# Two-layer transformer trunk with compressed, sliding-window and latent attention, gated output

A Trainium2 kernel in Tile, and a series of changes to it. Each change is traced through the code, then its result is given.

For each of two layers the kernel projects 1024 normalised tokens on TensorE, using float16 high and low parts of both operands, and runs attention units through `score`, `turn` and `values` with lags of two and four in `run`. While the `swa` units and then the `cmp`, `slc` and `win` units run, a generator (`second`, then `gate_path`) feeds later projections into the same loop. ScalarE does the exponentials and high parts, VectorE the low parts, reductions and scalings, GpSimd some additions and powers, and every DMA is issued on `nc.sync`. Tiles come from one SBUF pool and one PSUM pool by tag; tile dependences order the engines, and a tag's slot passes to the next tile once all accesses of the old one are done. `last_phase` overlaps latent attention with the gate, the output product, the residual and the next layer's normalisation.

## The inputs

The reference program's inputs, by name, type and shape:

~~~text
x: float32 [1, 1024, 1024]
w_in: float32 [2, 1024, 2732]
w_out: float32 [2, 1024, 1024]
norm_pre: float32 [2, 1024]
norm_post: float32 [2, 1024]
cmp_pos: float32 [2, 2, 32, 64]
cmp_w1: float32 [2, 2, 2048, 128]
cmp_w2: float32 [2, 2, 128, 64]
mla_q_norm: float32 [2, 256]
mla_w_uq: float32 [2, 256, 384]
mla_kv_norm: float32 [2, 128]
mla_w_ukv: float32 [2, 128, 512]
swa_sinks: float32 [2, 8]
rel_bias: float32 [12, 32]
~~~

## The kernel

This version passes the check below.

~~~python
import math
from contextlib import ExitStack
import numpy as np
import concourse.bass as bass
import concourse.tile as tile
from concourse import mybir
from concourse._compat import with_exitstack
from concourse.masks import make_identity
F16 = mybir.dt.float16
F32 = mybir.dt.float32
AF = mybir.ActivationFunctionType
OP = mybir.AluOpType
T = 1024
D = 1024
DEPTH = 2
NT = T // 128
KT = D // 128
EPS = 1e-6
SW = 256.0
SQ = 16.0
SP = 256.0
SM = 16.0
SEVAC = SQ / SW
ALPHA = 0.125 / (SQ * SQ)
ALPHA_B = 96.0 ** -0.5 / (SQ * SQ)
OSCALE = 1.0 / (SP * SQ)
NC_CMP = T // 16 - 1
MASKED = -1e30 / ALPHA
L_A = 1151
L_W = 255
L_C = 383
L_M = 126
O_A = 0
O_W = O_A + L_A
O_C = O_W + L_W
O_M = O_C + L_C
L_ALL = O_M + 16 * L_M
def t5_bucket(dist):
    dist = np.maximum(dist, 0)
    large = 16 + (np.log(np.maximum(dist, 1).astype(np.float32) / np.float32(16))
                  / np.float32(math.log(512 / 16)) * np.float32(16)).astype(np.int32)
    return np.where(dist < 16, dist, np.minimum(large, 31))
def bucket_rows():
    d_a = 1023 - np.arange(L_A)
    d_w = 639 - np.arange(L_W)
    d_c = 255 - np.arange(L_C)
    b, m = np.meshgrid(np.arange(16), np.arange(L_M), indexing="ij")
    d_m = (16 * (63 - m) + b - 31).reshape(-1)
    rows = np.zeros((33, L_ALL), np.float32)
    col = 0
    for d, ok in ((d_a, d_a >= 0), (d_w, d_w < 512), (d_c, (d_c >= 0) & (d_c < 128)), (d_m, d_m >= 0)):
        r = np.where(ok, t5_bucket(d), 32)
        rows[r, col + np.arange(d.size)] = 1.0
        col += d.size
    return rows
def rope_rows():
    half = 16
    inv = np.float32(10000.0) ** (-np.arange(half, dtype=np.float32) / np.float32(half))
    ang = (np.arange(T, dtype=np.float32)[:, None] * inv[None, :]).astype(np.float32)
    c = np.cos(ang.astype(np.float64)).astype(np.float32).T * np.float32(SEVAC)
    s = np.sin(ang.astype(np.float64)).astype(np.float32).T * np.float32(SEVAC)
    r = np.stack([np.tile(np.concatenate([c, c]), (4, 1)), np.tile(np.concatenate([-s, s]), (4, 1))], axis=1)
    return r.reshape(128, 2, 2, 512).transpose(2, 0, 1, 3)
def causal_strip():
    p = np.arange(128)[:, None]
    c = np.arange(128)[None, :]
    return np.where(p - c >= 0, 0.0, -1e30 / ALPHA_B).astype(np.float32)
def row_mask():
    return (np.arange(128) >= 31).astype(np.float32).reshape(128, 1)
@with_exitstack
def trunk(ctx, tc, a, out):
    nc = tc.nc
    pool = ctx.enter_context(tc.tile_pool(name="sb", bufs=1))
    psum = ctx.enter_context(tc.tile_pool(name="ps", bufs=1, space=bass.MemoryType.PSUM))
    uid = [0]
    def sb(shape, dtype, tag, bufs=1):
        uid[0] += 1
        return pool.tile(shape, dtype, tag=tag, name=f"{tag}_{uid[0]}", bufs=bufs)
    def view(base, off, shape, dtype):
        size = math.prod(shape[1:])
        v = base[:shape[0], off:off + (size if dtype == F32 else size // 2)]
        if dtype != F32:
            v = v.bitcast(dtype)
        if len(shape) > 2:
            names = "abcd"[:len(shape) - 1]
            v = v.rearrange(f"p ({' '.join(names)}) -> p {' '.join(names)}", **dict(zip(names, shape[1:])))
        return v
    BUFS = {"S": 3, "T": 2, "O": 1, "J": 2}
    def ps(tag):
        uid[0] += 1
        return psum.tile([128, 512], F32, tag=tag, name=f"ps{tag}_{uid[0]}", bufs=BUFS[tag])
    def split(src, scale, hi, lo):
        nc.scalar.activation(hi, src, AF.Copy, scale=scale)
        nc.vector.scalar_tensor_tensor(lo, src, scale, hi, op0=OP.mult, op1=OP.subtract)
    def dma(o, i):
        nc.sync.dma_start(o, i)
    class Ring:
        def __init__(self, base, off, size, slot=1):
            self.base, self.off, self.size, self.slot, self.at, self.live = base, off, size, slot, 0, []
        def take(self, shape, dtype):
            n = math.prod(shape[1:])
            n = n if dtype == F32 else n // 2
            if self.at + n > self.size:
                self.at = 0
            assert all(b <= self.at or a >= self.at + n for a, b in self.live)
            self.live.append((self.at, self.at + n))
            at = self.off + self.at
            self.at += -(-n // self.slot) * self.slot
            return view(self.base, at, shape, dtype)
        def done(self):
            self.live.pop(0)
    arena = sb([128, 7168], F32, "arena")
    HL = ((0, 0), (0, 1), (1, 0))
    ident = sb([128, 128], F32, "ident")
    make_identity(nc, ident)
    half_neg = sb([128, 8], F32, "halfneg")
    nc.vector.memset(half_neg, -0.5)
    cstrip = sb([128, 128], F32, "cstrip")
    rmask = sb([128, 1], F32, "rmask")
    zero = sb([128, 1], F32, "zero")
    nc.vector.memset(zero, 0.0)
    rows_d = nc.dram_tensor("bias_rows", (12, L_ALL), F32, kind="Internal").ap()
    rep_a = nc.dram_tensor("bias_rows_a", (4, 128, O_C), F32, kind="Internal").ap()
    rep_c = nc.dram_tensor("bias_rows_c", (8, 128, L_C), F32, kind="Internal").ap()
    z_d = nc.dram_tensor("gate_rows", (T, D), F32, kind="Internal").ap()
    x1_d = nc.dram_tensor("x_mid", (T, D), F32, kind="Internal").ap()
    def turn_by_dma(o, i):
        nc.sync.dma_start_transpose(o, i)
    def rstd_of(dst, ss, scale, n):
        nc.vector.tensor_scalar(dst, ss, scale, EPS, op0=OP.mult, op1=OP.add)
        nc.gpsimd.tensor_tensor(dst, dst, half_neg[:, :n], op=OP.pow)
    def row_bc(src, l, n):
        return bass.AP(tensor=src.tensor, offset=src.offset + l * n, ap=[[0, 128], [1, n]])
    def rows_ap(h, off, ap):
        return bass.AP(tensor=rows_d.tensor, offset=rows_d.offset + h * L_ALL + off, ap=ap)
    def strip_ap(r, h, off, n):
        pitch = r.shape[2]
        return bass.AP(tensor=r.tensor, offset=r.offset + h * 128 * pitch + off + 127, ap=[[pitch - 1, 128], [1, n]])
    plan = []
    for l in range(DEPTH):
        plan += [(l, g, h) for g in (10, 0, 12, 13, 1, 11, 4, 5, 3, 2, 6, 7, 8, 9, 20, 21, 22, 23) for h in range(2)]
    loaded = {}
    pending = list(plan)
    SIZE = {10: 8 * 204, 11: 1536}
    def load_next():
        if not pending:
            return
        l, g, h = pending.pop(0)
        n = SIZE.get(g, 2048) // 2
        ws = sb([128, T], F32, "ringS", 3)
        if g < 10:
            src = a["w_in"][l, g]
        elif g == 10:
            src = a["w_v"][l]
        elif g == 11:
            src = a["w_up"][l]
        elif g < 20:
            src = a["cmp_w1"][l, g - 12]
        else:
            src = a["w_out"][l, :, (g - 20) * 2048:(g - 19) * 2048]
        dma(ws[:, :n], src[:, h * n:(h + 1) * n])
        loaded[l, g, h] = ws
    def split_half(l, g, h, hi, lo):
        n = SIZE.get(g, 2048) // 2
        ws = loaded.pop((l, g, h))
        split(ws[:, :n], SW, hi[:, h * n:(h + 1) * n], lo[:, h * n:(h + 1) * n])
    def split_into(l, g, hi, lo):
        for h in range(2):
            split_half(l, g, h, hi, lo)
            load_next()
    def bias_setup():
        relT = sb([33, 12], F32, "relT")
        nc.vector.memset(relT[32:33, :], MASKED)
        dma(relT[:32, :], a["relT"])
        nc.vector.tensor_scalar(relT[:32, :], relT[:32, :], 1.0 / ALPHA, None, op0=OP.mult)
        for c0 in range(0, L_ALL, 1024):
            n = min(1024, L_ALL - c0)
            oh = arena[:33, 2048 + c0 % 2048:2048 + c0 % 2048 + T]
            dma(oh[:, :n], a["buckets"][:, c0:c0 + n])
            rw = arena[:12, 4096 + c0 % 2048:4096 + c0 % 2048 + T]
            for s in range(0, n, 512):
                m = min(512, n - s)
                p = ps("S")
                nc.tensor.matmul(p[:12, :m], relT, oh[:, s:s + m], start=True, stop=True)
                nc.scalar.activation(rw[:, s:s + m], p[:12, :m], AF.Copy)
            dma(rows_d[:, c0:c0 + n], rw[:, :n])
        for h in range(4):
            dma(rep_a[h], rows_ap(h, 0, [[0, 128], [1, O_C]]))
        for h in range(8):
            dma(rep_c[h], rows_ap(4 + h, O_C, [[0, 128], [1, L_C]]))
    def normed(hT, xt, xn, gpre, t, hl=None):
        ss = sb([128, 1], F32, "ss", 3)
        nc.scalar.activation(xn, xt, AF.Square, accum_out=ss)
        rs = sb([128, 1], F32, "rs", 3)
        rstd_of(rs, ss, 1.0 / D, 1)
        nc.vector.scalar_tensor_tensor(xn, xt, rs, gpre, op0=OP.mult, op1=OP.mult)
        if hl is not None:
            split(xn, 1.0, hl[:, 0], hl[:, 1])
            for i in range(2):
                turn_by_dma(hT[:, i, :, t * 128:(t + 1) * 128], hl[:, i])
            return
        for h in range(2):
            p = ps("T")
            for k in range(4):
                c = (4 * h + k) * 128
                nc.tensor.transpose(p[:, k * 128:(k + 1) * 128], xn[:, c:c + 128], ident)
            split(p.rearrange("p (k t) -> p k t", k=4), 1.0, hT[:, 0, 4 * h:4 * h + 4, t * 128:(t + 1) * 128],
                  hT[:, 1, 4 * h:4 * h + 4, t * 128:(t + 1) * 128])
    def first_norm(hT):
        r = sb([128, 4128], F32, "R16")
        gpre = view(arena, 0, [128, D], F32)
        for t in range(NT):
            xt = view(r, 1024 * (t % 4), [128, D], F32)
            dma(xt, a["x"][t * 128:(t + 1) * 128, :])
            if t == 0:
                dma(gpre, row_bc(a["norm_pre"], 0, D))
            if t in (1, 2, 3):
                load_next()
            normed(hT, xt, sb([128, D], F32, ("x", "tmp")[t % 2]), gpre, t)
    class Layer:
        pass
    def project(L, wh, sub, c, p):
        w = wh.rearrange("p s (k c) -> p s k c", k=KT)
        for k in range(KT):
            for i, (x, y) in enumerate(HL):
                nc.tensor.matmul(p, w[:, x, k, sub * 128:(sub + 1) * 128], L.hT[:, y, k, c * 512:(c + 1) * 512],
                                 start=(k == 0 and i == 0), stop=(k == KT - 1 and i == 2))
    def by_token(L, wh, width, t, p):
        w = wh.rearrange("p s (k c) -> p s k c", k=KT)
        for k in range(KT):
            for i, (x, y) in enumerate(((0, 0), (1, 0), (0, 1))):
                nc.tensor.matmul(p, L.hT[:, y, k, t * 128:(t + 1) * 128], w[:, x, k, :width],
                                 start=(k == 0 and i == 0), stop=(k == KT - 1 and i == 2))
    def split_w(l, g, base=None):
        n = SIZE.get(g, 2048)
        wh = view(sb([128, 2048], F32, "W", 2) if base is None else base, 0, [128, 2, n], F16)
        split_into(l, g, wh[:, 0], wh[:, 1])
        return wh
    def parts_of(L, p, scale=SEVAC):
        L.ntmp += 1
        t = view(L.sz, 512 * (L.ntmp % 2), [128, 2, 512], F16)
        split(p, scale, t[:, 0], t[:, 1])
        return t
    def all_parts(L, p, c):
        if c == 0:
            L.npair += 1
            L.pair = view(L.sz if L.npair % 2 else sb([128, D], F32, "x"), 0, [128, 2, T], F16)
        cs = slice(c * 512, (c + 1) * 512)
        split(p, SEVAC, L.pair[:, 0, cs], L.pair[:, 1, cs])
        return L.pair if c else None
    def stack(L, p, dst, h, c):
        t = all_parts(L, p, c)
        if t is not None:
            dma(dst[0:64, h], t[:64, 0])
            dma(dst[64:128, h], t[:64, 1])
            dma(dst[64:128, h + 1], t[64:, 0])
            dma(dst[0:64, h + 1], t[64:, 1])
    def rope_table(c):
        t = view(sb([128, D], F32, "x"), 0, [128, 2, 512], F32)
        dma(t, a["rope"][c])
        return t
    def turned(u, us, v, vs, table):
        t = view(sb([128, D], F32, "tmp"), 0, [128, 2, 512], F32)[us]
        nc.vector.tensor_tensor(t[:, 0], u[us], table[us, 0], op=OP.mult)
        nc.vector.tensor_tensor(t[:, 1], v[vs], table[vs, 1], op=OP.mult)
        nc.vector.tensor_tensor(t[:, 0], t[:, 0], t[:, 1], op=OP.add)
        return t[:, 0]
    def latent_tile(L, p, n, xn):
        ss = sb([128, 1], F32, "ss", 3)
        nc.scalar.activation(xn, p, AF.Square, scale=1.0 / SW, accum_out=ss)
        rs = sb([128, 1], F32, "rs", 3)
        rstd_of(rs, ss, 1.0 / n, 1)
        nc.vector.tensor_scalar(xn, p, rs, 1.0 / SW, op0=OP.mult, op1=OP.mult)
    def gained(ps_, g, hi, lo):
        nc.scalar.activation(hi, ps_, AF.Copy, scale=g)
        nc.vector.scalar_tensor_tensor(lo, ps_, g, hi, op0=OP.mult, op1=OP.subtract)
    def compress(L, l, w0):
        xs = [view(L.r, 1040 * s, [128, 2, 16, 65], F16) for s in range(2)]
        pe = sb([128, 2, 16], F32, "pe")
        dma(pe, a["cmp_pos"][l])
        for s in range(2):
            split(pe[:, s], SQ, xs[s][:, 0, :, 64], xs[s][:, 1, :, 64])
        for c in range(2):
            p = ps("J")
            project(L, w0, 1, c, p)
            for s in range(2):
                v = p[64 * s:64 * s + 64].rearrange("p (c j o) -> p o j c", j=8, o=2)
                for o in range(2):
                    dst = xs[s][64 * o:64 * o + 64, :, :8, 32 * c:32 * c + 32]
                    split(v[:, o], SEVAC, dst[:, 0], dst[:, 1])
        return xs
    def compress_hidden(L, l, xs):
        hid = L.hid = sb([128, 2, 64], F32, "hid")
        nc.vector.memset(hid, 0.0)
        hb = sb([128, 2], F32, "hb")
        w2 = L.w2 = sb([128, 192], F32, "w2")
        dma(w2, a["cmp_w2"][l])
        for s in range(2):
            nc.vector.tensor_copy(xs[s][:, :, 8:, 0:64], xs[s][:, :, :8, 1:65])
            w1 = split_w(l, 12 + s, arena[:, 2048 * (s + 1):2048 * (s + 2)])
            p = ps("J")
            for j in range(16):
                for i, (x, y) in enumerate(HL):
                    nc.tensor.matmul(p[:, :65], w1[:, x, j * 128:(j + 1) * 128], xs[s][:, y, j, :],
                                     start=(j == 0 and i == 0), stop=(j == 15 and i == 2))
            nc.vector.tensor_scalar(hb[:, s:s + 1], p[:, 64:65], 1.0 / (SW * SQ), None, op0=OP.mult)
            nc.scalar.activation(hid[:, s, :NC_CMP], p[:, :NC_CMP], AF.Silu, bias=hb[:, s:s + 1], scale=1.0 / (SW * SQ))
    def compressed(L):
        hid, w2 = L.hid, L.w2
        L.KM = sb([128, 2, 64], F16, "KM")
        L.VM = sb([128, 2, 2, 64], F16, "VM")
        nc.vector.memset(L.VM, 0.0)
        p = ps("T")
        nc.tensor.matmul(p[:, :64], w2[:, :128], hid[:, 0], start=True, stop=True)
        split(p[:, :64], SQ, L.KM[:, 0], L.KM[:, 1])
        for half in range(2):
            nc.tensor.matmul(p[64 * half:64 * half + 64, 128:192], hid[:, 1], w2[:, 128:], start=True, stop=True)
        for half in range(2):
            r = slice(64 * half, 64 * half + 64)
            split(p[r, 128:192], SQ, L.VM[r, half, 0], L.VM[r, half, 1])
    def first(L, l, wv):
        L.ntmp = L.npair = 0
        L.sz = sb([128, D], F32, "sz", 2)
        r = L.r = sb([128, 4128], F32, "R16")
        L.ckv = view(r, 0, [128, 2, T], F16)
        L.nrm = view(r, 1024, [128, 2, 2, 512], F16)
        L.up = view(r, 2080, [128, 2, 1536], F16)
        L.xn = [view(r, 3616 + 256 * i, [128, 256], F32) for i in range(2)]
        L.V = sb([128, 2, NT, 192], F16, "V")
        L.G = sb([128, NT, 12], F32, "G")
        for t in range(NT):
            p = ps("J")
            by_token(L, wv, 204, t, p[:, :204])
            split(p[:, :192], SEVAC, L.V[:, 0, t], L.V[:, 1, t])
            nc.vector.tensor_copy(L.G[:, t], p[:, 192:204])
        w0 = split_w(l, 0)
        xs = compress(L, l, w0)
        L.KA = sb([128, 2, 2, T], F16, "KA")
        for c in range(2):
            cs = slice(c * 512, (c + 1) * 512)
            p = ps("J")
            project(L, w0, 0, c, p)
            t = all_parts(L, p, c)
        for w in range(2):
            for half in range(2):
                dma(L.KA[half * 64:half * 64 + 64, w], t[w * 64:w * 64 + 64])
        compress_hidden(L, l, xs)
        nc.scalar.activation(L.G, L.G, AF.Sigmoid, scale=1.0 / SW)
        for h in range(4):
            nc.vector.tensor_mul(L.G[:, 0, 3 * h:3 * h + 1], L.G[:, 0, 3 * h:3 * h + 1], rmask)
        L.stC = view(arena, 0, [128, 8, 256], F32)
        for h in range(8):
            dma(L.stC[:, h], strip_ap(rep_c, h, 0, 256))
        L.nsink = sb([128, 8], F32, "nsink")
        dma(L.nsink, row_bc(a["sinks"], l, 8))
        nc.vector.tensor_scalar(L.nsink, L.nsink, -1.0, None, op0=OP.mult)
        L.gcols = sb([128, 3], F32, "gcols")
        dma(L.gcols, a["lat_norm"][l])
        L.w1 = split_w(l, 1)
        L.KC = sb([128, 2, T], F16, "KC")
        L.KB = sb([96, 4, 2, T], F16, "KB")
        for c in range(2):
            cs = slice(c * 512, (c + 1) * 512)
            table = rope_table(c)
            p = ps("J")
            project(L, L.w1, 0, c, p)
            split(p[:64], SEVAC, L.KC[:64, 0, cs], L.KC[:64, 1, cs])
            v = turned(p, slice(64, 96), p, slice(96, 128), table)
            split(v, 1.0, L.KB[64:96, 0, 0, cs], L.KB[64:96, 0, 1, cs])
        dma(L.KC[64:], L.KC[:64])
        for h in range(1, 4):
            dma(L.KB[64:96, h], L.KB[64:96, 0])
        split_into(l, 11, L.up[:, 0], L.up[:, 1])
        w4 = split_w(l, 4)
        L.QC = sb([128, 8, T], F16, "QC")
        for s in range(2):
            for c in range(2):
                p = ps("J")
                project(L, w4, s, c, p)
                stack(L, p, L.QC, 2 * s, c)
            if s == 0:
                compressed(L)
    def second(L, l):
        up = L.up
        w1 = L.w1.rearrange("p s (k c) -> p s k c", k=KT)[:, :, :, 128:]
        for c in range(2):
            pt = ps("T")
            for t in range(4):
                p = ps("J")
                tok = slice((4 * c + t) * 128, (4 * c + t + 1) * 128)
                for k in range(KT):
                    for i, (x, y) in enumerate(((0, 0), (1, 0), (0, 1))):
                        nc.tensor.matmul(p[:, :128], L.hT[:, y, k, tok], w1[:, x, k],
                                         start=(k == 0 and i == 0), stop=(k == KT - 1 and i == 2))
                xn = L.xn[t % 2][:, :128]
                latent_tile(L, p[:, :128], 128, xn)
                nc.tensor.transpose(pt[:, t * 128:(t + 1) * 128], xn, ident)
                yield 1.4
            cs = slice(c * 512, (c + 1) * 512)
            gained(pt, L.gcols[:, 2:3], L.ckv[:, 0, cs], L.ckv[:, 1, cs])
        w5 = split_w(l, 5)
        for s in range(2):
            for c in range(2):
                p = ps("J")
                project(L, w5, s, c, p)
                stack(L, p, L.QC, 4 + 2 * s, c)
                yield 5.2
        for i in range(2):
            for c in range(2):
                cs = slice(c * 512, (c + 1) * 512)
                p = ps("J")
                for k, (x, y) in enumerate(HL):
                    nc.tensor.matmul(p, up[:, x, 1024 + i * 128:1024 + (i + 1) * 128], L.ckv[:, y, cs],
                                     start=(k == 0), stop=(k == 2))
                t = all_parts(L, p, c)
                yield 0.7
            for w in range(2):
                dma(L.KB[:64, 2 * i + w], t[w * 64:w * 64 + 64])
        L.VB = sb([128, 2, NT, 256], F16, "VB")
        for t in range(NT):
            p = ps("J")
            for k, (x, y) in enumerate(HL):
                nc.tensor.matmul(p[:, :256], L.ckv[:, y, t * 128:(t + 1) * 128], up[:, x, 1280:1536],
                                 start=(k == 0), stop=(k == 2))
            split(p[:, :256], SEVAC, L.VB[:, 0, t], L.VB[:, 1, t])
            yield 0.4
        w3 = split_w(l, 3)
        L.QB = sb([96, 4, 2, T], F16, "QB")
        nrm = L.nrm
        for c in range(2):
            cs = slice(c * 512, (c + 1) * 512)
            for t in range(4):
                p = ps("J")
                by_token(L, w3, 256, 4 * c + t, p[:, :256])
                latent_tile(L, p[:, :256], 256, L.xn[t % 2])
                pt = ps("T")
                for k in range(2):
                    nc.tensor.transpose(pt[:, k * 128:(k + 1) * 128], L.xn[t % 2][:, k * 128:(k + 1) * 128], ident)
                for k in range(2):
                    gained(pt[:, k * 128:(k + 1) * 128], L.gcols[:, k:k + 1],
                           nrm[:, 0, k, t * 128:(t + 1) * 128], nrm[:, 1, k, t * 128:(t + 1) * 128])
                yield 2.8
            def group(g):
                p = ps("J")
                for k in range(2):
                    for i, (x, y) in enumerate(HL):
                        nc.tensor.matmul(p, up[:, x, k * 512 + g * 128:k * 512 + (g + 1) * 128], nrm[:, y, k],
                                         start=(k == 0 and i == 0), stop=(k == 1 and i == 2))
                return p
            for g in range(2):
                t = parts_of(L, group(g))
                for w in range(2):
                    dma(L.QB[:64, 2 * g + w, :, cs], t[w * 64:w * 64 + 64])
                yield 1.3
            table = rope_table(c)
            t = parts_of(L, turned(group(2), slice(0, 128), group(3), slice(0, 128), table), 1.0)
            for h in range(4):
                dma(L.QB[64:96, h, :, cs], t[32 * h:32 * h + 32])
            yield 2.6
        w2 = split_w(l, 2)
        L.QA = sb([128, 4, T], F16, "QA")
        for s in range(2):
            for c in range(2):
                p = ps("J")
                project(L, w2, s, c, p)
                stack(L, p, L.QA, 2 * s, c)
                yield 5.2
    def gate_path(L, l):
        zs = sb([128, D], F32, "sz", 2)
        w = split_w(l, 6)
        for g in range(6, 10):
            nxt = split_w(l, g + 1) if g < 9 else None
            for t in range(NT if g < 9 else 2):
                gate_columns(L, w, g, t, zs)
                yield 2.6
            w, L.wz = nxt, w
        L.zs = zs
    def gate_columns(L, w, g, t, zs):
        q = t // 2
        zt = view(zs, q % 2 * 512, [128, 2, 256], F32)
        p = ps("J")
        by_token(L, w, 256, t, p[:, :256])
        nc.scalar.activation(zt[:, t % 2], p[:, :256], AF.Copy, scale=1.0 / SW)
        if t % 2:
            dma(z_d[q * 256:(q + 1) * 256, (g - 6) * 256:(g - 5) * 256].rearrange("(t p) c -> p t c", p=128), zt)
    def ttr(o, i0, i1, alpha, init, acc):
        nc.vector.tensor_tensor_reduce(o, i0, i1, -alpha, init, OP.add, OP.min, acc)
    def expo(b, mx, sm):
        nc.scalar.activation(b, b, AF.Exp, bias=mx, scale=-1.0, accum_out=sm)
    BIGF = 3.0e38
    def own(q, h, n, qt):
        return q[:, h:h + n, qt * 128:(qt + 1) * 128].bitcast(F32)
    class Unit:
        def __init__(self, L, kind, qt, h, group, last, rings):
            self.rings = rings
            self.by_dma = len(rings) > 2 and qt >= BY_DMA[kind]
            self.L, self.kind, self.qt, self.h, self.group, self.last = L, kind, qt, h, group, last
            nk = 128 * (qt + 1)
            self.weight = {"slc": nk, "win": min(nk, 640), "cmp": 200, "swa": min(2 * nk, 512), "mla": nk}[kind] + 200
        def score(u):
            L, qt, kind, g = u.L, u.qt, u.kind, u.group
            if "mx" not in g:
                g["mx"] = sb([128, 8], F32, "mx", 4)
                g["sm"] = sb([128, 6], F32, "sm", 4)
            mx, sm = g["mx"], g["sm"]
            qs = slice(qt * 128, (qt + 1) * 128)
            u.pv = []
            if kind == "cmp":
                if "cm" not in g["tile"]:
                    cm = g["tile"]["cm"] = view(L.r, 3072 + 256 * (qt % 2), [128, 4, 64], F32)
                    for i in range(8):
                        dma(cm[i * 16:(i + 1) * 16, :, :NC_CMP],
                            rows_ap(0, O_M + 63 - 8 * qt - i, [[L_M, 16], [L_ALL, 4], [1, NC_CMP]]))
                cm = g["tile"]["cm"]
                b = u.b = u.rings[0].take([128, 128], F32)
                p = ps("S")
                for j in range(2):
                    h = u.h + j
                    r = slice(j * 64, j * 64 + 64)
                    for s in range(2):
                        nc.tensor.matmul(p[:, r], L.QA[:, h, qs], L.KM[:, s], start=(s == 0), stop=(s == 1))
                    ttr(b[:, r], p[:, r], cm[:, h], ALPHA, BIGF, mx[:, 3 * j:3 * j + 1])
                    expo(b[:, r], mx[:, 3 * j:3 * j + 1], sm[:, 3 * j:3 * j + 1])
                    u.pv.append((0, 3 * j, L.VM[:, j]))
                return
            if kind == "swa":
                k0 = max(0, qt - 1)
                nk = 128 * (qt + 1 - k0)
                p = ps("S")
                b = u.b = u.rings[0].take([128, 2 * nk], F32)
                for j in range(2):
                    h = u.h + j
                    col = h % 4
                    r = slice(j * nk, j * nk + nk)
                    for s in range(2):
                        nc.tensor.matmul(p[:, r], L.QC[:, h, qs], L.KC[:, s, k0 * 128:k0 * 128 + nk],
                                         start=(s == 0), stop=(s == 1))
                    ttr(b[:, r], p[:, r], L.stC[:, h, 256 - nk:], ALPHA, L.nsink[:, h:h + 1], mx[:, col:col + 1])
                    expo(b[:, r], mx[:, col:col + 1], sm[:, col:col + 1])
                    for i in range(nk // 128):
                        u.pv.append((len(u.pv), col, L.V[:, :, k0 + i, 128:192]))
                return
            h = u.h
            runs = [(max(0, qt - 3), qt + 1)]
            if qt > 3:
                runs.append((0 if kind != "win" else qt - 4, qt - 3))
            if kind == "mla":
                alpha, col, mid = ALPHA_B, h, 4 + h
                pairs = [(L.QB[:, h, x, qs], L.KB[:, h, y]) for x, y in HL]
            else:
                w = 0 if kind == "slc" else 1
                alpha, col, mid = ALPHA, 3 * (h % 2) + 1 + w, 6 + h % 2
                pairs = [(L.QA[:, h, qs], L.KA[:, w, s]) for s in range(2)]
            todo = []
            c = 0
            b = u.b = u.rings[0].take([128, sum(128 * (k1 - k0) for k0, k1 in runs)], F32)
            for k0, k1 in runs:
                n = 128 * (k1 - k0)
                p = ps("S")
                for i, (q, k) in enumerate(pairs):
                    nc.tensor.matmul(p[:, :n], q, k[:, k0 * 128:k1 * 128], start=(i == 0), stop=(i == len(pairs) - 1))
                if kind == "mla":
                    f = n if k1 <= qt else n - 128
                    cut = [(0, f, zero.to_broadcast([128, f]))] * (f > 0)
                    cut += [(f, 128, cstrip)] * (f < n)
                elif k1 > qt:
                    cut = [(0, n, L.stA[:, h, 768 - n:])]
                elif kind == "win":
                    cut = [(0, 128, L.stA[:, h, :128])]
                else:
                    f = n - 128
                    cut = [(0, f, L.stA[:, h, 128:129].to_broadcast([128, f]))] * (f > 0)
                    cut += [(f, 128, L.stA[:, h, 128:256])]
                for o, m, strip in cut:
                    todo.append((c + o, m, p[:, o:o + m], strip))
                for k in range(k0, k1):
                    v = L.VB[:, :, k, h * 64:(h + 1) * 64] if kind == "mla" else L.V[:, :, k, w * 64:(w + 1) * 64]
                    u.pv.append((len(u.pv), col, v))
                c += n
            init = BIGF
            for i, (o, m, src, strip) in enumerate(todo):
                acc = mx[:, col:col + 1] if i == len(todo) - 1 else mx[:, mid:mid + 1]
                ttr(b[:, o:o + m], src, strip, alpha, init, acc)
                init = acc
            expo(b[:, :c], mx[:, col:col + 1], sm[:, col:col + 1])
        def turn(u):
            n = u.b.shape[1] // 128
            u.pt = u.rings[1].take([128, 2, n, 128], F16)
            if u.by_dma:
                hl = view(u.rings[2](u), 0, [128, 2, 128 * n], F16)
                split(u.b, SP, hl[:, 0], hl[:, 1])
                turn_by_dma(u.pt.rearrange("p s k q -> p (s k) q"), hl.rearrange("p s k -> p (s k)"))
                u.rings[0].done()
                return
            for g in range(0, n, 4):
                m = min(4, n - g)
                p = ps("T")
                for i in range(m):
                    nc.tensor.transpose(p[:, i * 128:(i + 1) * 128], u.b[:, (g + i) * 128:(g + i + 1) * 128], ident)
                split(p[:, :m * 128].rearrange("p (k t) -> p k t", k=m), SP, u.pt[:, 0, g:g + m], u.pt[:, 1, g:g + m])
            u.rings[0].done()
        def values(u):
            g = u.group
            if "O" not in g:
                g["O"] = ps("O")
            last = {key: n for n, (_, key, _) in enumerate(u.pv)}
            seen = set()
            for n, (i, key, v) in enumerate(u.pv):
                for j, (x, y) in enumerate(HL):
                    nc.tensor.matmul(g["O"][:, key * 64:(key + 1) * 64], u.pt[:, x, i, :], v[:, y],
                                     start=(key not in seen and j == 0), stop=(last[key] == n and j == 2))
                seen.add(key)
            u.rings[1].done()
            if u.last:
                getattr(u, "end_" + u.last)()
        def end_swa(u):
            L, g = u.L, u.group
            h0 = u.h // 4 * 4
            sm, mx = g["sm"][:, :4], g["mx"][:, :4]
            e = sb([128, 4], F32, "es", 2)
            nc.vector.tensor_sub(e, mx, L.nsink[:, h0:h0 + 4])
            nc.scalar.activation(e, e, AF.Exp)
            nc.vector.tensor_add(sm, sm, e)
            rc = sb([128, 6], F32, "rc", 3)
            nc.vector.reciprocal(rc[:, :4], sm)
            nc.vector.tensor_scalar(rc[:, :4], rc[:, :4], OSCALE, None, op0=OP.mult)
            nc.vector.tensor_tensor(own(L.QC, h0, 4, u.qt), g["O"][:, :256].rearrange("p (k d) -> p k d", d=64),
                                    rc[:, :4].unsqueeze(2).to_broadcast([128, 4, 64]), op=OP.mult)
        def end_win(u):
            L, g = u.L, u.group
            h0 = u.h // 2 * 2
            rc = sb([128, 6], F32, "rc", 3)
            nc.vector.reciprocal(rc, g["sm"])
            nc.vector.scalar_tensor_tensor(rc, rc, OSCALE, L.G[:, u.qt, 3 * h0:3 * h0 + 6], op0=OP.mult, op1=OP.mult)
            t = sb([128, D], F32, "tmp")[:, :384]
            tv = t.rearrange("p (h b d) -> p h b d", h=2, b=3)
            nc.vector.tensor_tensor(t.rearrange("p (k d) -> p k d", d=64),
                                    g["O"][:, :384].rearrange("p (k d) -> p k d", d=64),
                                    rc.unsqueeze(2).to_broadcast([128, 6, 64]), op=OP.mult)
            nc.gpsimd.tensor_tensor(tv[:, :, 0], tv[:, :, 0], tv[:, :, 1], op=OP.add)
            nc.gpsimd.tensor_tensor(own(L.QA, h0, 2, u.qt), tv[:, :, 0], tv[:, :, 2], op=OP.add)
        def end_mla(u):
            L, g, qt = u.L, u.group, u.qt
            sz = g["sz"]
            rc = sb([128, 6], F32, "rc", 3)
            nc.vector.reciprocal(rc[:, :4], g["sm"][:, :4])
            nc.vector.tensor_scalar(rc[:, :4], rc[:, :4], OSCALE, None, op0=OP.mult)
            for h in range(4):
                s = sz[:, 256 + h * 64:256 + (h + 1) * 64]
                nc.vector.scalar_tensor_tensor(s, g["O"][:, h * 64:(h + 1) * 64], rc[:, h:h + 1], s,
                                               op0=OP.mult, op1=OP.mult)
    BY_DMA = {"cmp": NT, "slc": 3, "win": 3, "swa": 1, "mla": 0}
    def run(units, filler, total, lag_t, lag_v):
        whole = sum(u.weight for u in units) or 1
        done = spent = 0.0
        more = True
        n = len(units)
        for i in range(n + lag_v):
            if i < n:
                units[i].score()
                done += units[i].weight
            if 0 <= i - lag_t < n:
                units[i - lag_t].turn()
            if 0 <= i - lag_v < n:
                units[i - lag_v].values()
            while more and spent < total * done / whole:
                w = next(filler, None)
                more = w is not None
                spent += w or 0
        for _ in filler:
            pass
    def swa_units(L):
        r = []
        part = sb([128, D], F32, "sz", 2)
        def hl(u):
            return part[:, 256 * (u.h % 4):256 * (u.h % 4) + 512]
        rings = Ring(arena, 2048, 2560), Ring(arena, 4608, 2560), hl
        for hg in (0, 4):
            for qt in range(NT):
                g = {}
                r.append(Unit(L, "swa", qt, hg, g, None, rings))
                r.append(Unit(L, "swa", qt, hg + 2, g, "swa", rings))
        return r
    def nsa_units(L):
        r = []
        part = sb([128, D], F32, "sz", 2)
        part2 = sb([128, D], F32, "KC")
        def hl(u):
            return part if u.kind == "slc" else part2
        rings = Ring(arena, 0, 3584), Ring(arena, 3584, 3584), hl
        for qt in range(NT):
            tile = {}
            for h in (0, 2):
                g = {"tile": tile}
                r.append(Unit(L, "cmp", qt, h, g, None, rings))
                for j in range(2):
                    r.append(Unit(L, "slc", qt, h + j, g, None, rings))
                    r.append(Unit(L, "win", qt, h + j, g, "win" if j else None, rings))
        return r
    def third(L, l):
        L.r = sb([128, 4128], F32, "R16")
        L.stA = view(L.r, 0, [128, 4, 768], F32)
        for i in range(2):
            nc.vector.memset(view(L.r, 3072 + 256 * i, [128, 4, 64], F32)[:, :, 63:], MASKED)
        for h in range(4):
            dma(L.stA[:, h, :128], strip_ap(rep_a, h, O_W, 128))
            dma(L.stA[:, h, 128:], strip_ap(rep_a, h, O_A + 384, 640))
    AHEAD = 2
    ZDONE = NT - 3
    def last_phase(L, l, x_src, x_dst):
        mts = [view(arena, 1024, [128, 2, KT, 128], F16), sb([128, 2, KT, 128], F16, "V")]
        hT = None
        if l + 1 < DEPTH:
            gpre = view(arena, 0, [128, D], F32)
            dma(gpre, row_bc(a["norm_pre"], l + 1, D))
        r = sb([128, 4128], F32, "R16")
        wo = [view(r, 2048 * i, [128, 2, 2, D], F16) for i in range(2)]
        gpost = sb([128, D], F32, "KC")
        dma(gpost, row_bc(a["norm_post"], l, D))
        def weights():
            halves = [(l, 20 + i, h) for i in range(4) for h in range(2)] + [(l + 1, 10, h) for h in range(2)]
            for n, (li, g, h) in enumerate(halves):
                if li == l:
                    if n == 2 * len(wo):
                        wo.append(view(sb([128, 2048], F32, "W", 2), 0, [128, 2, 2, D], F16))
                    w = wo[g - 20].rearrange("p s k c -> p s (k c)")
                elif li < DEPTH:
                    if h == 0:
                        nxt["wv"] = view(sb([128, 2048], F32, "KA"), 0, [128, 2, SIZE[10]], F16)
                    w = nxt["wv"]
                if li < DEPTH:
                    split_half(li, g, h, w[:, 0], w[:, 1])
                if n in (5, 8):
                    nxt["hl", n == 8] = view(sb([128, T], F32, "ringS", 3), 0, [128, 2, D], F16)
                else:
                    load_next()
                yield
        nxt = {}
        rings = Ring(arena, 2048, 3072, T), Ring(arena, 5120, 2048, T)
        turn_at, values_at = 1, 2
        if l + 1 == DEPTH:
            turn_at, values_at = 1, 4
            rings = rings[0], Ring(arena, 5120, 2048)
        tiles = [{} for _ in range(NT)]
        units = []
        def room(qt):
            if l + 1 < DEPTH or qt < 2:
                return rings
            if "room" not in nxt:
                spare = sb([128, 8192], F32, "HT")
                def hl(u):
                    return spare[:, 4096 + 2048 * (u.h % 2):]
                nxt["room"] = Ring(spare, 0, 4096, T), hl
            return (rings[0],) + nxt["room"]
        n = 4 * NT
        def gate(qt):
            sz = tiles[qt]["sz"] = sb([128, D], F32, "sz", 2)
            dma(sz, z_d[qt * 128:(qt + 1) * 128, :])
            nc.scalar.activation(sz, sz, AF.Silu)
            for c, q, h in ((0, L.QA, 4), (512, L.QC, 8)):
                s = sz[:, c:c + 64 * h].rearrange("p (k d) -> p k d", d=64)
                nc.gpsimd.tensor_tensor(s, s, own(q, 0, h, qt), op=OP.mult)
        def mixed(qt):
            g = tiles[qt]
            hl = nxt["hl", 0]
            split(g["sz"], SM, hl[:, 0], hl[:, 1])
            g["mt"] = mts[qt % 2]
            turn_by_dma(g["mt"].rearrange("p s k q -> p (s k) q"), hl.rearrange("p s k -> p (s k)"))
        def product(qt, q):
            g = tiles[qt]
            h = q // 2
            cs = slice(h * 512, (h + 1) * 512)
            if q == 0:
                g["y"] = sb([128, D], F32, "tmp")
                g["ss"] = sb([128, 2], F32, "ssy", 3)
                g["x"] = sb([128, D], F32, "x")
                dma(g["x"], x_src[qt * 128:(qt + 1) * 128, :])
            if q % 2 == 0:
                g["p"] = ps("J")
            p = g["p"]
            for k in range(4 * (q % 2), 4 * (q % 2) + 4):
                for i, (x, w) in enumerate(HL):
                    nc.tensor.matmul(p, g["mt"][:, x, k], wo[k // 2][:, w, k % 2, cs],
                                     start=(k == 0 and i == 0), stop=(k == KT - 1 and i == 2))
            if q % 2:
                y = g["y"][:, cs]
                nc.vector.tensor_tensor(y, p, gpost[:, cs], op=OP.mult)
                nc.scalar.activation(p, p, AF.Square, scale=D ** -0.5, accum_out=g["ss"][:, h:h + 1])
        def outcome(qt):
            g = tiles[qt]
            xt, y, ss = g["x"], g["y"], g["ss"]
            rs = sb([128, 1], F32, "rs", 3)
            nc.vector.tensor_scalar(rs, ss[:, 0:1], ss[:, 1:2], EPS * (SM * SW) ** 2, op0=OP.add, op1=OP.add)
            nc.gpsimd.tensor_tensor(rs, rs, half_neg[:, :1], op=OP.pow)
            nc.vector.scalar_tensor_tensor(xt, y, rs, xt, op0=OP.mult, op1=OP.add)
            dma(x_dst[qt * 128:(qt + 1) * 128, :], xt)
            if hT is not None:
                normed(hT, xt, y, gpre, qt, nxt["hl", 1])
        prep = weights()
        gate(0)
        for i in range(n + values_at + AHEAD + 5):
            if i < n:
                if i % 4 == 0:
                    qt = i // 4
                    units += [Unit(L, "mla", qt, h, tiles[qt], "mla" if h == 3 else None, room(qt)) for h in range(4)]
                units[i].score()
            if 0 <= i - turn_at < n:
                units[i - turn_at].turn()
            if 0 <= i - values_at < n:
                units[i - values_at].values()
            if i + 2 < NT:
                gate_columns(L, L.wz, 9, i + 2, L.zs)
            if i == ZDONE and l + 1 < DEPTH:
                hT = sb([128, 2, KT, T], F16, "HT")
            if i % 4 == 2 and i // 4 + 1 < NT:
                gate(i // 4 + 1)
            next(prep, None)
            if i in (0, 6):
                next(prep, None)
            t, j = divmod(i - values_at - 3, 4)
            if j == 0 and 0 <= t < NT:
                mixed(t)
            t, j = divmod(i - values_at - 3 - AHEAD, 4)
            if 0 <= t < NT:
                product(t, j)
            if j == 0 and 0 < t <= NT:
                outcome(t - 1)
        for _ in range(2):
            load_next()
        return hT, nxt.get("wv")
    hT = sb([128, 2, KT, T], F16, "HT")
    first_norm(hT)
    dma(cstrip, a["causal"])
    dma(rmask, a["row_mask"])
    bias_setup()
    wv = view(sb([128, 2048], F32, "KA"), 0, [128, 2, SIZE[10]], F16)
    split_into(0, 10, wv[:, 0], wv[:, 1])
    for l in range(DEPTH):
        L = Layer()
        L.hT = hT
        first(L, l, wv)
        run(swa_units(L), second(L, l), 80.0, 2, 4)
        third(L, l)
        run(nsa_units(L), gate_path(L, l), 75.0, 2, 4)
        hT, wv = last_phase(L, l, a["x"] if l == 0 else x1_d, x1_d if l < DEPTH - 1 else out)
def lay_out(inp):
    f = {k: np.asarray(v) for k, v in inp.items()}
    w = f["w_in"]
    o = np.cumsum([0, 256, 384, 12, 256, 128, 32, 512, 128, 1024])
    aq, akv, ag, bcq, bckv, bkr, cq, ckv, z = [np.arange(o[i], o[i + 1]) for i in range(9)]
    kv = [akv[64 * i:64 * i + 64] for i in range(6)]
    swap = np.concatenate([bkr[16:], bkr[:16]])
    groups = [np.concatenate([kv[2], kv[4], kv[0], kv[1]]),
              np.concatenate([ckv[:64], bkr, swap, bckv]),
              aq, bcq, cq[:256], cq[256:], z[:256], z[256:512], z[512:768], z[768:]]
    cols = np.stack(groups)
    def by_partition(m):
        n = m.shape[-1]
        return np.ascontiguousarray(m.reshape(DEPTH, KT, 128, n).transpose(0, 2, 1, 3).reshape(DEPTH, 128, KT * n))
    d = {"x": f["x"].reshape(T, D)}
    d["w_in"] = np.stack([by_partition(w[:, :, c]) for c in cols], axis=1)
    d["w_v"] = by_partition(w[:, :, np.concatenate([kv[3], kv[5], ckv[64:], ag])])
    d["w_out"] = by_partition(f["w_out"])
    uq = f["mla_w_uq"].reshape(DEPTH, 256, 4, 96)
    uq = np.concatenate([uq[..., :64].reshape(DEPTH, 256, 256), uq[..., 64:].reshape(DEPTH, 256, 128),
                         np.roll(uq[..., 64:], 16, axis=-1).reshape(DEPTH, 256, 128)], axis=-1).reshape(DEPTH, 2, 128, 512)
    uq = uq.transpose(0, 2, 1, 3).reshape(DEPTH, 128, 1024)
    ukv = f["mla_w_ukv"].reshape(DEPTH, 128, 4, 128)
    d["w_up"] = np.concatenate([uq, ukv[..., :64].reshape(DEPTH, 128, 256),
                                ukv[..., 64:].reshape(DEPTH, 128, 256)], axis=-1)
    d["lat_norm"] = np.concatenate([f["mla_q_norm"].reshape(DEPTH, 2, 128), f["mla_kv_norm"].reshape(DEPTH, 1, 128)],
                                   axis=1).transpose(0, 2, 1)
    d["cmp_w1"] = f["cmp_w1"].reshape(DEPTH, 2, 16, 128, 128).transpose(0, 1, 3, 2, 4).reshape(DEPTH, 2, 128, 2048)
    w2 = f["cmp_w2"]
    d["cmp_w2"] = np.concatenate([w2[:, 0], w2[:, 0], w2[:, 1]], axis=-1)
    d["cmp_pos"] = f["cmp_pos"].reshape(DEPTH, 2, 16, 128).transpose(0, 3, 1, 2)
    d["norm_pre"] = f["norm_pre"]
    d["norm_post"] = f["norm_post"]
    d["sinks"] = f["swa_sinks"]
    d["relT"] = f["rel_bias"].T
    d["buckets"] = bucket_rows()
    d["rope"] = rope_rows()
    d["causal"] = causal_strip()
    d["row_mask"] = row_mask()
    return {k: np.ascontiguousarray(v) for k, v in d.items()}
_INS = ['x', 'w_in', 'w_out', 'norm_pre', 'norm_post', 'cmp_pos', 'cmp_w1', 'cmp_w2', 'mla_q_norm', 'mla_w_uq',
        'mla_kv_norm', 'mla_w_ukv', 'swa_sinks', 'rel_bias']
_OUTS = [((1, 1024, 1024), 'float32')]
def kernel(**inputs):
    import concourse.bacc as _bacc
    from concourse.bass_utils import run_bass_kernel_spmd as _run
    nc = _bacc.Bacc("TRN2", target_bir_lowering=False, num_devices=1)
    arrays, aps = {}, {}
    for name, v in lay_out({k: inputs[k] for k in _INS}).items():
        arrays[f"in_{name}_dram"] = v
        aps[name] = nc.dram_tensor(f"in_{name}_dram", v.shape, mybir.dt.from_np(v.dtype), kind="ExternalInput").ap()
    out = nc.dram_tensor("out_0_dram", _OUTS[0][0], F32, kind="ExternalOutput").ap()
    with tile.TileContext(nc) as tc:
        trunk(tc, aps, out.rearrange("b t d -> (b t) d"))
    r = _run(nc, [arrays], core_ids=[0])
    return r.results[0]["out_0_dram"]
~~~

## The check

Each version is built for the chip and then run in the instruction-level simulator with its race detector on. The run must end, and the outputs must be finite and agree with the reference within bounds. A version can fail by a data race (a PSUM bank conflict among them), a semaphore race, a deadlock, NaN or inf, wrong values, a read of memory that it has not written, or a refusal by the build. The simulator fills memory that was never written with NaN and refuses most reads of bytes that still belong to an earlier tile. Tile gives a tile its slot at its first write; tiles of one tag take their slots in the order in which the code first writes them, while other ready work may be reordered; a deadlock over slots is found when the kernel is built.

## Change 1, to the kernel above

This one passes the check and is taken as given; some later changes start from it.

~~~diff
--- before.py
+++ after.py
@@ -889,13 +889,13 @@
 def kernel(**inputs):
     import concourse.bacc as _bacc
     from concourse.bass_utils import run_bass_kernel_spmd as _run
-    nc = _bacc.Bacc("TRN2", target_bir_lowering=False, num_devices=1)
+    nc = _bacc.Bacc("TRN2", target_bir_lowering=False, num_devices=1, dynamic_dma_scratch_size=1024)
     arrays, aps = {}, {}
     for name, v in lay_out({k: inputs[k] for k in _INS}).items():
         arrays[f"in_{name}_dram"] = v
         aps[name] = nc.dram_tensor(f"in_{name}_dram", v.shape, mybir.dt.from_np(v.dtype), kind="ExternalInput").ap()
     out = nc.dram_tensor("out_0_dram", _OUTS[0][0], F32, kind="ExternalOutput").ap()
-    with tile.TileContext(nc) as tc:
+    with tile.TileContext(nc, schedule_with_timeline_sim=True) as tc:
         trunk(tc, aps, out.rearrange("b t d -> (b t) d"))
     r = _run(nc, [arrays], core_ids=[0])
     return r.results[0]["out_0_dram"]
~~~

## Change 2, on top of change 1

~~~diff
--- before.py
+++ after.py
@@ -683,10 +683,10 @@
         return r
     def nsa_units(L):
         r = []
-        part = sb([128, D], F32, "sz", 2)
-        part2 = sb([128, D], F32, "KC")
+        parts = {"slc": [sb([128, D], F32, "sz", 2), sb([128, D], F32, "stage_slc")],
+                 "win": [sb([128, D], F32, "KC"), sb([128, 640], F32, "stage_win")]}
         def hl(u):
-            return part if u.kind == "slc" else part2
+            return parts[u.kind][u.h % 2]
         rings = Ring(arena, 0, 3584), Ring(arena, 3584, 3584), hl
         for qt in range(NT):
             tile = {}
~~~

The change gives `nsa_units` four staging tiles in place of two, chosen by `u.kind` and `u.h % 2`, two of them under the added tags `stage_slc` and `stage_win`. Two things are to be checked: whether the two added tags fit in SBUF beside all the other tags and the DMA scratch, and whether each tile in `parts` holds the largest view that `turn` takes of it.

`stage_slc` has 1024 float32 columns, 4096 bytes per partition, and `stage_win` has 640, 2560 bytes: 6656 in all. The large tags take 206976: `HT` 32768, `arena` 28672, `R16` 16512, `KB`, `QB` and `QC` 16384 each, `W` 16384, `ringS` 12288, `KA`, `VB` and `QA` 8192 each, `sz` 8192, `V` 6144, and `x`, `tmp` and `KC` 4096 each. The small tags stay under 5120, so the sum is below 218752. The Trainium skill's SBUF page gives 224 KiB per partition, and a scratch of 1024 leaves 228352 bytes. Both tags fit.

`turn` takes `view(u.rings[2](u), 0, [128, 2, 128 * n], F16)`, which covers 128 × n float32 columns. A `slc` unit at `qt` 7 spans 4 + 4 blocks, 1024 columns, the width of both its tiles. A `win` unit spans 4 + 1 blocks at most, 640 columns, against widths of 1024 and 640. `BY_DMA["cmp"]` is 8, above every `qt`, so `cmp` units take the TensorE path and never index `parts`. Every view lies inside its tile. The `sz` and `KC` tiles keep their first writers and only lose later users to the added tiles, and each added tag serves one tile per layer, so no circle of slot waits is added.

Verdict: it passes the check.

Result: the version passed the check.

## Change 3, to the kernel above

~~~diff
--- before.py
+++ after.py
@@ -638,7 +638,8 @@
                                     g["O"][:, :384].rearrange("p (k d) -> p k d", d=64),
                                     rc.unsqueeze(2).to_broadcast([128, 6, 64]), op=OP.mult)
             nc.gpsimd.tensor_tensor(tv[:, :, 0], tv[:, :, 0], tv[:, :, 1], op=OP.add)
-            nc.gpsimd.tensor_tensor(own(L.QA, h0, 2, u.qt), tv[:, :, 0], tv[:, :, 2], op=OP.add)
+            for j in range(2):
+                nc.gpsimd.tensor_tensor(own(L.QA, h0 + j, 1, u.qt), tv[:, j:j + 1, 0], tv[:, j:j + 1, 2], op=OP.add)
         def end_mla(u):
             L, g, qt = u.L, u.group, u.qt
             sz = g["sz"]
~~~

The change splits the last GpSimd addition of `end_win` into two, one per head, each writing one head's slice of `L.QA`. Two things are to be checked: whether `own(L.QA, h0 + j, 1, u.qt)` and the slices of `tv` agree in shape and name the same head, and whether every score that reads those columns of `L.QA` as queries is ordered before the write.

`own(L.QA, h0 + j, 1, u.qt)` slices 128 partitions, one head and 128 float16 columns, and its bitcast gives [128, 1, 64] float32. `tv` is `t` seen as two heads, three branches and 64 columns, so `tv[:, j:j + 1, 0]` and `tv[:, j:j + 1, 2]` are [128, 1, 64] too. The `pv` keys are `3 * j` for `cmp` and `3 * (h % 2) + 1 + w` for the others, and `h0` is even, so index j of `tv` holds head `h0 + j`. Shapes and heads agree, and the two writes are disjoint.

Five units share a group: one `cmp`, two `slc` and two `win`. Their scores read `L.QA[:, h, qs]` of these two heads and this query tile. `end_win` is reached from `values` of the fifth unit, four trips of `run` after that unit's `score`, so all five reads stand earlier in the code. Each new write overlaps its head's reads, and Tile makes the GpSimd write wait for those TensorE reads. `gate` reads the same columns afterwards, behind both writes.

Verdict: it passes the check.

Result: the version passed the check.

## Change 4, on top of change 3

~~~diff
--- before.py
+++ after.py
@@ -383,27 +383,34 @@
     def second(L, l):
         up = L.up
         w1 = L.w1.rearrange("p s (k c) -> p s k c", k=KT)[:, :, :, 128:]
-        for c in range(2):
-            pt = ps("T")
-            for t in range(4):
-                p = ps("J")
-                tok = slice((4 * c + t) * 128, (4 * c + t + 1) * 128)
-                for k in range(KT):
-                    for i, (x, y) in enumerate(((0, 0), (1, 0), (0, 1))):
-                        nc.tensor.matmul(p[:, :128], L.hT[:, y, k, tok], w1[:, x, k],
-                                         start=(k == 0 and i == 0), stop=(k == KT - 1 and i == 2))
-                xn = L.xn[t % 2][:, :128]
-                latent_tile(L, p[:, :128], 128, xn)
-                nc.tensor.transpose(pt[:, t * 128:(t + 1) * 128], xn, ident)
-                yield 1.4
-            cs = slice(c * 512, (c + 1) * 512)
-            gained(pt, L.gcols[:, 2:3], L.ckv[:, 0, cs], L.ckv[:, 1, cs])
+        held = {}
+        def latent_turn(t):
+            if t % 4 == 0:
+                held["pt"] = ps("T")
+            pt = held["pt"]
+            nc.tensor.transpose(pt[:, t % 4 * 128:(t % 4 + 1) * 128], L.xn[t % 2][:, :128], ident)
+            if t % 4 == 3:
+                cs = slice(t // 4 * 512, (t // 4 + 1) * 512)
+                gained(pt, L.gcols[:, 2:3], L.ckv[:, 0, cs], L.ckv[:, 1, cs])
+        for t in range(NT):
+            p = ps("J")
+            tok = slice(t * 128, (t + 1) * 128)
+            for k in range(KT):
+                for i, (x, y) in enumerate(((0, 0), (1, 0), (0, 1))):
+                    nc.tensor.matmul(p[:, :128], L.hT[:, y, k, tok], w1[:, x, k],
+                                     start=(k == 0 and i == 0), stop=(k == KT - 1 and i == 2))
+            latent_tile(L, p[:, :128], 128, L.xn[t % 2][:, :128])
+            if t:
+                latent_turn(t - 1)
+            yield 1.4
         w5 = split_w(l, 5)
         for s in range(2):
             for c in range(2):
                 p = ps("J")
                 project(L, w5, s, c, p)
                 stack(L, p, L.QC, 4 + 2 * s, c)
+                if s == 0 and c == 0:
+                    latent_turn(NT - 1)
                 yield 5.2
         for i in range(2):
             for c in range(2):
@@ -427,26 +434,22 @@
         w3 = split_w(l, 3)
         L.QB = sb([96, 4, 2, T], F16, "QB")
         nrm = L.nrm
-        for c in range(2):
+        def query_turn(t):
+            pt = ps("T")
+            ts = slice(t % 4 * 128, (t % 4 + 1) * 128)
+            for k in range(2):
+                nc.tensor.transpose(pt[:, k * 128:(k + 1) * 128], L.xn[t % 2][:, k * 128:(k + 1) * 128], ident)
+            for k in range(2):
+                gained(pt[:, k * 128:(k + 1) * 128], L.gcols[:, k:k + 1], nrm[:, 0, k, ts], nrm[:, 1, k, ts])
+        def group(g):
+            p = ps("J")
+            for k in range(2):
+                for i, (x, y) in enumerate(HL):
+                    nc.tensor.matmul(p, up[:, x, k * 512 + g * 128:k * 512 + (g + 1) * 128], nrm[:, y, k],
+                                     start=(k == 0 and i == 0), stop=(k == 1 and i == 2))
+            return p
+        def queries(c):
             cs = slice(c * 512, (c + 1) * 512)
-            for t in range(4):
-                p = ps("J")
-                by_token(L, w3, 256, 4 * c + t, p[:, :256])
-                latent_tile(L, p[:, :256], 256, L.xn[t % 2])
-                pt = ps("T")
-                for k in range(2):
-                    nc.tensor.transpose(pt[:, k * 128:(k + 1) * 128], L.xn[t % 2][:, k * 128:(k + 1) * 128], ident)
-                for k in range(2):
-                    gained(pt[:, k * 128:(k + 1) * 128], L.gcols[:, k:k + 1],
-                           nrm[:, 0, k, t * 128:(t + 1) * 128], nrm[:, 1, k, t * 128:(t + 1) * 128])
-                yield 2.8
-            def group(g):
-                p = ps("J")
-                for k in range(2):
-                    for i, (x, y) in enumerate(HL):
-                        nc.tensor.matmul(p, up[:, x, k * 512 + g * 128:k * 512 + (g + 1) * 128], nrm[:, y, k],
-                                         start=(k == 0 and i == 0), stop=(k == 1 and i == 2))
-                return p
             for g in range(2):
                 t = parts_of(L, group(g))
                 for w in range(2):
@@ -457,6 +460,15 @@
             for h in range(4):
                 dma(L.QB[64:96, h, :, cs], t[32 * h:32 * h + 32])
             yield 2.6
+        for t in range(NT):
+            p = ps("J")
+            by_token(L, w3, 256, t, p[:, :256])
+            latent_tile(L, p[:, :256], 256, L.xn[t % 2])
+            if t:
+                query_turn(t - 1)
+            yield 2.8
+            if t == 4:
+                yield from queries(0)
         w2 = split_w(l, 2)
         L.QA = sb([128, 4, T], F16, "QA")
         for s in range(2):
@@ -464,7 +476,11 @@
                 p = ps("J")
                 project(L, w2, s, c, p)
                 stack(L, p, L.QA, 2 * s, c)
+                if s == 0 and c == 0:
+                    query_turn(NT - 1)
                 yield 5.2
+                if s == 0 and c == 0:
+                    yield from queries(1)
     def gate_path(L, l):
         zs = sb([128, D], F32, "sz", 2)
         w = split_w(l, 6)
~~~

The change delays the latent and query transposes in `second` by one token tile, and runs `queries(0)` and `queries(1)` inside later loops. Two things are to be checked: whether `latent_turn` and `query_turn` fill `L.ckv` and `nrm` before each is read, and whether the `x` and `J` slots that `queries(1)` needs can come free between the two halves of the `L.pair` that `stack` is filling.

`latent_turn(NT - 1)` stands in the first trip of the `w5` loop, before the loop that multiplies `L.ckv`, and its t = 7 makes the second call of `gained`. `query_turn(3)` runs at t = 4 just before `queries(0)`, and `query_turn(NT - 1)` runs before `queries(1)`. The halves of `L.xn` alternate, so `L.ckv` and `nrm` are filled in time.

`L.npair` is 1 after `KA`, 3 after `w4`, 5 after `w5` and 7 after the up-projection. For `w2` with s = 0 it becomes 8, so `L.pair` is a tile of `x`, which has one slot. `stack` reads it only at c = 1. Between the halves, `queries(1)` asks for another `x` tile in `rope_table`.

`group(2)` and `group(3)` fill both `J` banks, and `turned` must read them together with that table. The table waits for `L.pair`; `L.pair` waits for the DMAs of c = 1; these wait for `project`, whose bank is the third `J`; both banks wait for `turned`, and `turned` for the table. First writes within a tag keep code order, so the circle is closed.

Verdict: it deadlocks.

Result: the version deadlocked.

~~~text
DeadlockException: Deadlock detected!
Tile VM_895_8400 (needed by I-8401, InstMemset from kernel.py::312) is waiting for a slot of tag 'VM' of pool 'sb' (bufs=1); all of that tag's slots are held by VM_117_991.
Tile W_353_3035 (needed by I-3036, InstActivation from kernel.py::93) is waiting for a slot of tag 'W' of pool 'sb' (bufs=2); all of that tag's slots are held by W_304_2589, W_350_3026.
Tile x_323_2747 (needed by I-2748, InstDMACopy from kernel.py::96) is waiting for a slot of tag 'x' of pool 'sb' (bufs=1); all of that tag's slots are held by x_309_2624.
Tile ringS_354_3038 (needed by I-3039, InstDMACopy from kernel.py::96) is waiting for a slot of tag 'ringS' of pool 'sb' (bufs=3); all of that tag's slots are held by ringS_306_2596, ringS_351_3029, ringS_352_3033.
[cut]
~~~

## Change 5, to the kernel above

~~~diff
--- before.py
+++ after.py
@@ -383,21 +383,26 @@
     def second(L, l):
         up = L.up
         w1 = L.w1.rearrange("p s (k c) -> p s k c", k=KT)[:, :, :, 128:]
-        for c in range(2):
-            pt = ps("T")
-            for t in range(4):
-                p = ps("J")
-                tok = slice((4 * c + t) * 128, (4 * c + t + 1) * 128)
-                for k in range(KT):
-                    for i, (x, y) in enumerate(((0, 0), (1, 0), (0, 1))):
-                        nc.tensor.matmul(p[:, :128], L.hT[:, y, k, tok], w1[:, x, k],
-                                         start=(k == 0 and i == 0), stop=(k == KT - 1 and i == 2))
-                xn = L.xn[t % 2][:, :128]
-                latent_tile(L, p[:, :128], 128, xn)
-                nc.tensor.transpose(pt[:, t * 128:(t + 1) * 128], xn, ident)
-                yield 1.4
-            cs = slice(c * 512, (c + 1) * 512)
-            gained(pt, L.gcols[:, 2:3], L.ckv[:, 0, cs], L.ckv[:, 1, cs])
+        held = {}
+        def latent_turn(t):
+            if t % 4 == 0:
+                held["pt"] = ps("T")
+            pt = held["pt"]
+            nc.tensor.transpose(pt[:, t % 4 * 128:(t % 4 + 1) * 128], L.xn[t % 2][:, :128], ident)
+            if t % 4 == 3:
+                cs = slice(t // 4 * 512, (t // 4 + 1) * 512)
+                gained(pt, L.gcols[:, 2:3], L.ckv[:, 0, cs], L.ckv[:, 1, cs])
+        for t in range(NT):
+            p = ps("J")
+            tok = slice(t * 128, (t + 1) * 128)
+            for k in range(KT):
+                for i, (x, y) in enumerate(((0, 0), (1, 0), (0, 1))):
+                    nc.tensor.matmul(p[:, :128], L.hT[:, y, k, tok], w1[:, x, k],
+                                     start=(k == 0 and i == 0), stop=(k == KT - 1 and i == 2))
+            latent_tile(L, p[:, :128], 128, L.xn[t % 2][:, :128])
+            if t:
+                latent_turn(t - 1)
+            yield 1.4
         w5 = split_w(l, 5)
         for s in range(2):
             for c in range(2):
~~~

The change rewrites the latent loop of `second` so that `latent_turn(t - 1)` transposes the previous token tile after `latent_tile` has normalised the current one. Two things are to be checked: whether each half of `L.xn` keeps its tile until `latent_turn` has read it, and whether `gained` has written both halves of `L.ckv` before the up-projection matmuls read them.

`latent_tile` at trip t writes `L.xn[t % 2]`, and `latent_turn(t - 1)` then transposes the other half. That half is next written at trip t + 1, behind the transpose in code, so Tile orders the write after the read. Tiles 0 to 6 are kept until they are read.

The loop runs t = 0 to 7, so `latent_turn` receives 0 to 6. `gained` runs only where `t % 4 == 3`, which is met by 3 alone. It writes `L.ckv` columns 0 to 511; tiles 4 to 6 reach a second `pt` that is never evacuated, and tile 7 is never turned.

The up-projection with c = 1 and the `VB` loop with t = 4 to 7 read columns 512 to 1023. `L.ckv` lies at offset 0 of `L.r`, 1024 float32 columns, inside the 1040 columns where `compress` and `compress_hidden` filled `xs[0]`. The bytes are written and belong to the same tile, so finite stale data is read. Latent keys and values of tokens 512 and above are wrong, and so are those tokens' outputs.

Verdict: it gives wrong values.

Result: the version gave wrong values.

~~~text
output 0 (1, 1024, 1024): relative error 7.913e-01 (under 2e-2 is asked for); farthest at (0, 719, 469): -5.688154697418213 for 3.7640509605407715
~~~

## Change 6, on top of change 1

~~~diff
--- before.py
+++ after.py
@@ -895,7 +895,7 @@
         arrays[f"in_{name}_dram"] = v
         aps[name] = nc.dram_tensor(f"in_{name}_dram", v.shape, mybir.dt.from_np(v.dtype), kind="ExternalInput").ap()
     out = nc.dram_tensor("out_0_dram", _OUTS[0][0], F32, kind="ExternalOutput").ap()
-    with tile.TileContext(nc, schedule_with_timeline_sim=True) as tc:
+    with tile.TileContext(nc) as tc:
         trunk(tc, aps, out.rearrange("b t d -> (b t) d"))
     r = _run(nc, [arrays], core_ids=[0])
     return r.results[0]["out_0_dram"]
~~~

The change removes `schedule_with_timeline_sim=True` from the `TileContext`, returning to the default scheduler, and keeps `dynamic_dma_scratch_size=1024`. Two things are to be checked: whether the default order gives every tile of the tags `sz`, `x` and `J` its slot without a cycle of waits, and whether no DMA in the kernel needs more descriptor scratch than the 1024 bytes reserved.

`gate(1)` stands at i = 2 of the `last_phase` loop, while `zs` and the tile of `gate(0)` can hold both `sz` slots. The remaining users of `zs` are `gate_columns` for tiles 2 to 7, at i = 0 to 5. They read `L.hT` and `L.wz` and touch nothing of `gate(1)`, so the default scheduler can run them past the waiting load. `zs` then frees its slot.

`x` has one slot, and `product(t, 0)` asks for it before `outcome(t - 1)` in code. That outcome needs nothing of tile t, so it can go first. For `J`, the six banks of `gate_columns` precede the first `product`, at i = 7 or, in the last layer, i = 9. In `second`, `group(2)` and `group(3)` hold two banks while `turned` reads a table requested earlier, after the preceding `L.pair` in `x` was read. No cycle arises. The code, the slots and the scheduler are those of the first kernel, which passes.

`dma` and `turn_by_dma` both issue on `nc.sync`. The Trainium skill's DMA page says that HWDGE, the path of SP, has no SBUF descriptor ring; the scratch serves SWDGE from GpSimd. These DMAs take nothing from the 1024 bytes.

Verdict: it passes the check.

Result: the version passed the check.

## Change 7, on top of change 2

~~~diff
--- before.py
+++ after.py
@@ -895,7 +895,7 @@
         arrays[f"in_{name}_dram"] = v
         aps[name] = nc.dram_tensor(f"in_{name}_dram", v.shape, mybir.dt.from_np(v.dtype), kind="ExternalInput").ap()
     out = nc.dram_tensor("out_0_dram", _OUTS[0][0], F32, kind="ExternalOutput").ap()
-    with tile.TileContext(nc, schedule_with_timeline_sim=True) as tc:
+    with tile.TileContext(nc) as tc:
         trunk(tc, aps, out.rearrange("b t d -> (b t) d"))
     r = _run(nc, [arrays], core_ids=[0])
     return r.results[0]["out_0_dram"]
~~~

The change returns the `TileContext` to its default scheduler, keeping the four staging tiles of `nsa_units` and the reduced DMA scratch. Two things are to be checked: whether the `sz` and `KC` tiles in `parts` get their slots under the default order without a cycle with `zs`, `L.KC` or `gpost`, and whether `stage_slc` and `stage_win` fit in SBUF beside the other tags.

`zs` is first written by the filler in the first trip of `run`; the `sz` tile of `parts` comes at `qt` 3, where `BY_DMA["slc"]` first admits a unit. Their two slots come from `L.sz` and the staging tile of `swa_units`, whose readers all belong to `first`, `second` and the `swa` units. In `last_phase`, `gate(1)` at i = 2 may wait for `zs`, but `zs` needs only `gate_columns` up to i = 5, which reads `L.hT` and `L.wz`. The default scheduler can run that past the waiting load.

`KC` has one slot. `L.KC` is read last by the `swa` scores, the `win` tile by the turn of head 2 at `qt` 7, and `gpost` by `product`. Each stands before the next tile's first write in code and needs nothing from it, so neither tag closes a circle. Each added tag serves one tile per layer, and the other tags are used as in the first kernel, which passes with this scheduler.

The added tags take 4096 and 2560 bytes. The others take 206976 in large tags, from `HT` at 32768 down to `KC` at 4096, and under 5120 in small ones. The total is below 218752, against 229376 − 1024 = 228352.

Verdict: it passes the check.

Result: the version passed the check.
